# A change to a kernel

A Trainium2 kernel in raw Bass. Each change is traced through the code before it is run; then its result is given, and at the end why.

## The inputs

From the reference program:

~~~python
D_MODEL = 1024
BATCH = 1
SEQ = 256
DEPTH = 1
D_MIX = D_MODEL
GLA_HEADS = 4
GLA_DV = (D_MIX // 2) // GLA_HEADS
GLA_DK = GLA_DV // 2
GLA_LOWRANK = 16
GLA_TAU = 16.0
GLA_CHUNK = 16
ATT_HEADS = 8
ATT_HD = (D_MIX - GLA_HEADS * GLA_DV) // ATT_HEADS
DILATIONS = ((128, 1), (512, 4), (2048, 16))
ATT_BLOCK = 128
N_GROUPS = 4
EXPERTS_PER_GROUP = 8
N_EXPERTS = N_GROUPS * EXPERTS_PER_GROUP
TOP_K = 2
D_FF_EXPERT = 512
MOE_BLOCK = 128
EPS = 1e-6
GLA_QK = GLA_HEADS * GLA_DK
GLA_V = GLA_HEADS * GLA_DV
ATT_W = ATT_HEADS * ATT_HD
IN_SIZES = (GLA_QK, GLA_QK, GLA_V, GLA_V, GLA_LOWRANK, ATT_W, ATT_W, ATT_W)
IN_SPLITS = tuple(sum(IN_SIZES[:i + 1]) for i in range(len(IN_SIZES) - 1))
IN_COLS = sum(IN_SIZES)
CTX_LEN = 256
GRID_W = 64
CHUNK = 64
HG_DK = 128
HG_HEADS = D_MODEL // HG_DK
HG_DV = D_MODEL // HG_HEADS
HG_FDIM = HG_HEADS * HG_DK
HG_VDIM = HG_HEADS * HG_DV
ML_HEADS = 4
ML_DV = D_MODEL // ML_HEADS
ML_DK = ML_DV // 2
ML_QKDIM = ML_HEADS * ML_DK
def setup_inputs(seed=0):
    out = dict(first_inputs(seed))
    for name, value in second_inputs(seed + 1).items():
        if name != "x":
            out[name + "_2"] = value
    return out
def setup_inputs(seed=0):
    import zlib
    import numpy as np
    out = dict(_drawn_inputs(seed))
    spreads = {}
    factors = {'router_group_b': 6.566,
     'router_expert_b': 3.429,
     'ctx_2': 2.771,
     'b_ada_2': 2.693,
     'norm1_g_2': 8.0,
     'norm2_g_2': 11.787,
     'hg_lb_logits_2': 6.852,
     'hg_norm_g_2': 8.0,
     'ml_conv_b_2': 64.0,
     'ml_norm_g_2': 44.694,
     'b_group_2': 20.003,
     'b_router_2': 46.504,
     'final_norm_g_2': 7.995,
     'ml_conv_w_2': 6.702}
    for name, (base, spread) in spreads.items():
        noise = np.random.default_rng([zlib.crc32(name.encode()), seed]).standard_normal(out[name].shape)
        drawn = base * np.exp(spread * noise) if base else spread * noise
        out[name] = jnp.asarray(drawn.astype(out[name].dtype))
    for name, factor in factors.items():
        out[name] = (out[name] * factor).astype(out[name].dtype)
    return out
~~~

## The kernel

This version passes the check below. Parts that the changes do not touch are left out, as marked.

~~~python
from contextlib import ExitStack, contextmanager
import concourse.bass as bass
from concourse import mybir
ALU = mybir.AluOpType
ACT = mybir.ActivationFunctionType
AX_X = mybir.AxisListType.X
F32 = mybir.dt.float32
I32 = mybir.dt.int32
U8 = mybir.dt.uint8
P = 128
D = 1024
T = 256
TT = T // P
KD = D // P
EPS = 1e-6
BANK = 512
LEVELS = (1, 2, 4, 8, 16, 32, 64)
GH, GDK, GDV, GLR = 4, 64, 128, 16
AH, AHD = 8, 64
HH, HDK, HDV = 8, 128, 128
MH, MDK, MDV = 4, 128, 256
# ... lines 22 to 24 left out
FF = 512
KF = FF // P
# ... lines 27 to 30 left out
        self.sem, self.n = sem, 0
# ... lines 32 to 38 left out
def phase(nc, tag):
    sems = []
    with ExitStack() as st:
        def sb(name, shape, dt=F32):
            return st.enter_context(nc.sbuf_tensor(tag + name, shape, dt))
        def sem(name):
            sems.append(nc.alloc_semaphore(tag + name))
            return sems[-1]
# ... lines 47 to 54 left out
    c.ring = sb("weight_ring", [P, 6, KD * FF])
# ... lines 56 to 69 left out
    c.ps = stack.enter_context(nc.psum_tensor("ps", [P, 8, BANK], F32))
# ... lines 71 to 82 left out
    c.S = c.states[:, 0:2 * D].rearrange("p (d n) -> p d n", d=2)
# ... lines 84 to 116 left out
def load_one(c, sp, sems, u, which, W, e=None, third=None):
    e = bass.ds(u, 1) if e is None else e
    slot = 3 * u + which
    if which == 2:
        src = W[2][0, e].rearrange("o (p k) f -> p o (k f)", k=KF)
    else:
        src = W[which][0, e].rearrange("o (p k) f -> p o (k f)", k=KD)
    dst = c.ring[:, slot, :] if u < 2 else third[:, which, :]
    sp.dma_start(dst.rearrange("p (o n) -> p o n", o=1), src).then_inc(sems[slot], 16)
# ... lines 126 to 130 left out
def keep_busy(c, pe, bank, n):
    for _ in range(n):
        pe.matmul(c.ps[:, bank, 0:P], c.ident[:], c.ident[:], start=True, stop=True, skip_group_check=True)
# ... lines 134 to 136 left out
def mixer1(c, t, mod):
    nc, ps, h = c.nc, c.ps, c.h
    with phase(nc, "m1_") as (st, sb, sem):
# ... lines 140 to 142 left out
        nT = sb("nT", [P, KD, T])
        sq = sb("sq", [P, D])
        gcol = sb("gcol", [P, KD])
        stat = sb("stat", [P, 2, 16])
# ... lines 147 to 151 left out
        home, at = {}, 0
# ... lines 153 to 166 left out
        cnt, add = (home[x].rearrange("p (t n) -> p t n", t=TT) for x in ("cnt", "add"))
# ... lines 168 to 194 left out
        dist, part = Mf[:, 0:T].bitcast(I32), Mf[:, T:2 * T].bitcast(I32)
# ... lines 196 to 200 left out
        s_sq, s_stat, s_rstd, s_n = sem("squares"), sem("stat"), sem("rstd"), sem("normed")
# ... lines 202 to 239 left out
        def _(sp):
# ... lines 241 to 253 left out
            W = [t[x] for x in ("expert_w1", "expert_w3", "expert_w2")]
# ... lines 255 to 317 left out
        def _(pe):
# ... lines 319 to 372 left out
            def weighted_values():
                pe.wait_ge(s_PTe, len(PT_GROUPS))
                pe.wait_ge(s_evac, NJ)
                for hh in range(4):
                    for it in range(TT):
                        for jt in range(it + 1):
                            for par in range(2):
                                a = 2 * hh + par
                                p = PT1[:, a, :] if jt else PT0[:, a, it * P:(it + 1) * P]
                                at = (hh % 2) * T + it * P
# ... lines 383 to 432 left out
            def h_transposes(g):
                tile, half = divmod(g, 2)
                for x in range(2):
                    pe.wait_ge(s_h, g + 1 + (x if g == 3 else 0))
                    for q in (2 * x, 2 * x + 1):
                        k = 4 * half + q
                        bank, at = (0, q - 2) if g == 3 and x else (g, q)
# ... lines 440 to 532 left out
        def _(act):
# ... lines 534 to 554 left out
            def take(j):
# ... lines 556 to 558 left out
                if kind == "T":
                    dst = (aqT, akT)[x][:, i, :] if x < 2 else (qT, kT)[i // 2][:, i % 2, :]
                    scale = GDK ** -0.5 if x == 2 and i < 2 else 1.0
                    ins = act.activation(dst, ps[:, bank, 0:T], ACT.Copy, scale=scale)
                elif kind == "N":
                    dst = {3: gr, 4: gv, 5: av}[x][:, i, :]
# ... lines 565 to 574 left out
            def level(l):
# ... lines 576 to 578 left out
                act.activation(d[:, :, 0, :], d[:, :, 0, :], ACT.Exp, scale=-1.0 / 16).then_inc(s_E, 1)
                act.activation(d[:, :, 1, :], d[:, :, 1, :], ACT.Exp, scale=1.0 / 16).then_inc(s_E, 1)
# ... lines 581 to 595 left out
            for g, (it, jt, half) in enumerate(PT_GROUPS):
                act.wait_ge(s_PT, g + 1)
                hs = slice(half * 4, half * 4 + 4)
                dst = PT1[:, hs, :] if jt else PT0[:, hs, it * P:(it + 1) * P]
                act.activation(dst, ps[:, g % 4, :].rearrange("p (a n) -> p a n", a=4), ACT.Copy).then_inc(s_PTe, 1)
# ... lines 601 to 604 left out
            act.activation(mpart[:], ps[:, 7, :], ACT.Copy).then_inc(s_mptk, 1)
# ... lines 606 to 614 left out
            for b in range(2):
                act.wait_ge(s_pv, b + 1)
                act.activation(catA[:, 2 * b:2 * b + 2, :].rearrange("p k n -> p (k n)"), ps[:, 4 + b, :], ACT.Copy).then_inc(s_pvtk, 1)
# ... lines 618 to 624 left out
            for tt in range(TT):
                act.activation(cjunk, xc[:, tt, :].rearrange("p (x n) -> p x n", x=2), ACT.Square,
                               accum_out=hstat[:, 0, 4 + tt:5 + tt]).then_inc(s_csq, 1)
                if tt == 0:
                    act.wait_ge(s_csq, 1)
            for tt in range(TT):
                act.wait_ge(s_ctr, tt + 1)
                act.activation(catG[:, :, tt * P:(tt + 1) * P], ps[:, 2 + tt, :].rearrange("p (k n) -> p k n", k=4), ACT.Copy).then_inc(s_cT, 1)
            act.wait_ge(s_crs, 2)
            for tt in range(TT):
                act.activation(xc[:, tt, :], xc[:, tt, :], ACT.Copy, scale=hstat[:, 1, 6 + tt:7 + tt]).then_inc(s_cxn, 1)
            def squares(g):
                tile, half = divmod(g, 2)
                act.wait_ge(s_h, g + 1 + (g == 3))
                act.activation(hjunk[tile][:, half * 512:half * 512 + 512], h[:, tile, half * 512:half * 512 + 512], ACT.Square,
                               accum_out=hstat[:, 0, g:g + 1]).then_inc(s_hsq, 1)
            def take_hT(g):
# ... lines 642 to 644 left out
                act.activation(hT[:, 4 * half:4 * half + ks, tile * P:(tile + 1) * P], ps[:, g, 0:ks * P].rearrange("p (k n) -> p k n", k=ks),
                               ACT.Copy).then_inc(s_hca, 1)
# ... lines 647 to 655 left out
        def _(dve):
# ... lines 657 to 661 left out
            dve.tensor_tensor_reduce(sq[:], h[:, 0, :], h[:, 0, :], 1.0, 0.0, ALU.mult, ALU.add, stat[:, 0, 0:1]).then_inc(s_sq, 1)
            dve.wait_ge(s_sq, 2)
            dve.tensor_scalar(stat[:, 0, 0:TT], stat[:, 0, 0:TT], 1.0 / D, EPS, ALU.mult, ALU.add).then_inc(s_stat, 1)
            dve.wait_ge(s_rstd, 1)
            dve.tensor_scalar(n[:, 0, :], h[:, 0, :], stat[:, 1, 0:1], None, ALU.mult).then_inc(s_n, 1)
# ... lines 667 to 710 left out
            def shift(it):
                s, w = ((S0[:], P), (S1, T))[it]
                link(dve.tensor_reduce(amax[:, it, :], s, AX_X, ALU.max))
                dve.tensor_tensor(s, s, amax[:, it, :][:, :, None].to_broadcast([P, AH, w]), ALU.subtract).then_inc(s_sub, 1)
            def weights(it):
# ... lines 716 to 720 left out
                dve.tensor_tensor(s, s, den[:, it, :][:, :, None].to_broadcast([P, AH, w]), ALU.mult).then_inc(s_P, 1)
# ... lines 722 to 775 left out
            dve.tensor_scalar(stat[:, 0, 0:8], stat[:, 0, 0:8], 1.0 / GDV, EPS, ALU.mult, ALU.add).then_inc(s_ostat, 1)
# ... lines 777 to 796 left out
def context(c, t, sb, sem, nT, sq, wide):
    ps = c.ps
# ... lines 799 to 809 left out
        for at, what, r in {"mk": [(s + 2, "mk_tr", 0)], "mv": [(s + 2, "C", 0), (s + 3, "C", 1)], "hv": [],
                            "hf": [(s + 2, "hf_tr", 0), (s + 2, "hf_tr", 1), (s + 3, "states", 0), (s + 3, "states", 1)]}[kind]:
# ... lines 812 to 814 left out
    nth, used = {}, {6: 0, 7: 0}
# ... lines 816 to 824 left out
    half = c.ctx_w
# ... lines 826 to 829 left out
    V = big[:].rearrange("p (t d) -> p t d", t=TT)
# ... lines 831 to 836 left out
    XW = T + 2
# ... lines 838 to 856 left out
    s_xt, s_n, s_raw, s_g, s_mv, s_rows = (sem("ctx_" + a) for a in ("x_tr", "nT", "raw", "gates", "moved", "rows_in"))
    s_az, s_ln, s_mend, s_ex = (sem("ctx_" + a) for a in ("az", "ln", "mend", "row_exp"))
    s_fill, s_take = {b: sem(f"ctx_bank{b}_filled") for b in (6, 7)}, {b: sem(f"ctx_bank{b}_taken") for b in (6, 7)}
# ... lines 860 to 888 left out
    def act_rows(act):
        act.wait_ge(s_gm, 2)
        for b in range(4):
            act.wait_ge(s_xt, b + 1)
            for k in (2 * b, 2 * b + 1):
                ins = act.activation(nT[:, k, :], ps[:, b, (k % 2) * T:(k % 2 + 1) * T], ACT.Identity,
                                     scale=mcol[:, 0, k:k + 1], bias=c.modc[:, 1, k:k + 1])
            ins.then_inc(s_n, 1)
    def act_gates(act):
# ... lines 898 to 901 left out
        act.activation(LI, ps[0:MH, 6, :].rearrange("p (d n) -> p d n", d=2), ACT.Copy).then_inc(s_rows, 1)
        act.activation(LF, ps[0:MH, 7, :].rearrange("p (d n) -> p d n", d=2), ACT.Copy).then_inc(s_rows, 1)
# ... lines 904 to 916 left out
    def pe_bank(pe, what, g, r, b):
        if nth[what, g, r, b] > 1:
            pe.wait_ge(s_take[b], nth[what, g, r, b] - 1)
        return ps[:, b, :]
    def pe_early(pe, i, last=False):
        for what, g, r in late if last else early[i]:
            a = units[g][1]
            if what == "gate_cols":
                pe.wait_ge(s_ex, 2)
                o = pe_bank(pe, what, g, r, 6)
                for tile in range(TT):
                    for d in range(2):
                        at = (tile * 2 + d) * MH
                        mm = pe.matmul(o[:, at:at + MH], LF[:, d, tile * P:(tile + 1) * P], c.ident[0:MH, 0:MH], start=True, stop=True)
                mm.then_inc(s_fill[6], 1)
            elif what in ("mk_tr", "hf_tr"):
# ... lines 933 to 939 left out
                for h2 in range(2):
                    for tile in range(TT):
                        at = (h2 * TT + tile) * P
                        mm = pe.transpose(o[:, at:at + P], src[:, h2, tile * P:(tile + 1) * P], c.ident[:])
                mm.then_inc(s_fill[b], 1)
            elif what == "C":
                for b in (6, 7):
                    pe.wait_ge(s_take[b], nth["proj", g, 0, b])
                at = (2 * a + r) * P
# ... lines 949 to 953 left out
            else:
                h0 = 4 * (a % 2) + 2 * r
                b = 6 + r
                pe.wait_ge(s_take[b], nth["hf_tr", g, r, b])
# ... lines 958 to 963 left out
    def pe_main(pe, i):
# ... lines 965 to 986 left out
        for b in (6, 7):
# ... lines 988 to 994 left out
            else:
                for j in range(2):
                    for k in range(KD // 2):
                        k8, at = 4 * second + k, (2 * (b - 6) + j) * P
# ... lines 999 to 1004 left out
    def act_early(act, i, last=False):
# ... lines 1006 to 1015 left out
        for what, g, r in late if last else early[i]:
            a = units[g][1]
            if what == "hf_tr":
                act.wait_ge(s_fill[6 + r], nth[what, g, r, 6 + r])
                act.activation(kdT[r].rearrange("p x t n -> p (x t n)"), ps[:, 6 + r, :], ACT.Copy).then_inc(s_take[6 + r], 1)
            elif what == "C":
                for d in range(2):
                    act.wait_ge(s_fill[6 + d], nth[what, g, r, 6 + d])
                    act.activation(c.C[:, d, 2 * a + r, :], ps[:, 6 + d, 0:VW], ACT.Copy).then_inc(s_take[6 + d], 1)
            elif what == "states":
                d, h0 = a // 2, 4 * (a % 2) + 2 * r
                act.wait_ge(s_fill[6 + r], nth[what, g, r, 6 + r])
                act.activation(c.S[:, d, h0 * P:(h0 + 2) * P], ps[:, 6 + r, 0:2 * P], ACT.Copy).then_inc(s_take[6 + r], 1)
# ... lines 1029 to 1032 left out
    def act_main(act, i):
# ... lines 1034 to 1046 left out
        for j in range(2):
# ... lines 1048 to 1061 left out
            ins.then_inc(s_take[b], 1)
    def dve_start(dve):
        link = lambda ins: c.vch(dve, ins)
        link(dve.memset(Vm[:, :, :, MDV:VW], 1.0))
        dve.memset(Xc, 0.0).then_inc(s_pad, 1)
    def dve_step(dve, i):
        link = lambda ins: c.vch(dve, ins)
        rev = lambda v, d: v[:, ::-1] if d else v
        if i == 1:
# ... lines 1071 to 1076 left out
            dve.tensor_tensor(lbl[:], lbl[:], lbm[:, :, None, :].to_broadcast([P, 2, 2, HH]), ALU.subtract).then_inc(s_lb, 1)
        if i == 2:
# ... lines 1079 to 1085 left out
            link(dve.tensor_reduce(mend[:, :, 0], LI, AX_X, ALU.max))
# ... lines 1087 to 1096 left out
        for what, g, r in early[i]:
            if what == "gate_cols":
                dve.wait_ge(s_fill[6], nth[what, g, r, 6])
                dve.tensor_copy(gcols[:].rearrange("p t d a -> p (t d a)"), ps[:, 6, 0:16]).then_inc(s_take[6], 1)
                dve.wait_ge(s_take[6], nth[what, g, r, 6])
            elif what == "mk_tr":
                dve.wait_ge(s_fill[7], nth[what, g, r, 7])
                for tile in range(TT):
                    for d in range(2):
                        ins = dve.tensor_tensor(kw[:, d, tile, 256 * g:256 * g + 256].rearrange("p (a n) -> p a n", a=2),
                                                ps[:, 7, :].rearrange("p (a t n) -> p a t n", a=2, t=TT)[:, :, tile, :],
                                                gcols[:, tile, d, 2 * g:2 * g + 2][:, :, None].to_broadcast([P, 2, P]), ALU.mult)
                ins.then_inc(s_take[7], 1)
# ... lines 1110 to 1113 left out
        if i in at_step and unit(at_step[i])[1] and units[unit(at_step[i])[0]][0] in ("mk", "hf"):
            g = unit(at_step[i])[0]
            kind, a = units[g]
            for j in range(2):
                dve.wait_ge(s_take[6 + j], nth["proj", g, 0, 6 + j])
            if kind == "mk":
                for j in range(2):
                    ch = 2 * a + j
                    src, dst = Xc[:, j * XW:j * XW + T + 4], Kc[g][:, j, :]
                    link(dve.tensor_scalar(dst, src[:, 0:T], cw[:, 0, ch:ch + 1], cb[:, ch:ch + 1], ALU.mult, ALU.add))
                    for w in range(1, CONV_W):
                        ins = dve.scalar_tensor_tensor(dst, src[:, w:w + T], cw[:, w, ch:ch + 1], dst, ALU.mult, ALU.add)
# ... lines 1126 to 1128 left out
            else:
# ... lines 1130 to 1134 left out
                for r in range(2):
                    for j in range(2):
                        f, h1 = Fb[r][:, j, 1:T + 1], 4 * (a % 2) + 2 * r + j
                        link(dve.tensor_scalar(f, f, c.oml[:, d, h1:h1 + 1], c.lb[:, d, h1:h1 + 1], ALU.mult, ALU.add))
                        fs = f[:, ::-1] if d == 0 else f
                        link(dve.tensor_tensor_scan(fs, fs, c.ones[:, 0:1].to_broadcast([P, T]), 1.0, ALU.mult, ALU.mult))
# ... lines 1141 to 1146 stand in the diff
    x.pe_transposes, x.pe_gates, x.pe_moves, x.pe_early, x.pe_main = pe_transposes, pe_gates, pe_moves, pe_early, pe_main
    x.dve_start, x.dve_step = dve_start, dve_step
    return x
def moe(c, t, w, last):
    nc, ps, h = c.nc, c.ps, c.h
    with phase(nc, w["tag"]) as (st, sb, sem):
# ... lines 1153 to 1158 left out
        if mod is not None:
            gate_m = sb("gate_m", [P, 256])
        if last:
            free = h[:].rearrange("p t d -> p (t d)")
            wide, frow = free[:, 0:D].rearrange("p (v n) -> p v n", v=8), free[:, D:2 * D]
            srow, wrow = (free[:, a:a + 2 * T].rearrange("p (a n) -> p a n", a=2) for a in (0, 2 * T))
            cmp = frow[0:1, 0:(MAXBLK - NE) * NE].rearrange("p (b e) -> p b e", e=NE)
            tri = c.mask_x[:].rearrange("p l n -> p (l n)").bitcast(F32)[:, 0:P]
            GwT = c.wg[:].rearrange("p k n -> p (k n)")
            fifth = sb("fifth_down", [P, KD * FF])
        else:
            wide, frow = sb("wide", [P, 8, P]), sb("final_row", [P, D])
# ... lines 1171 to 1175 left out
        if SETS == 3:
            nT, sq = third[:, 1, 0:KD * T].rearrange("p (k n) -> p k n", k=KD), third[:, 0, 0:D]
        else:
            nT = sb("nT", [P, KD, T])
            sq = sb("sq", [P, D])
        stat = sb("stat", [P, 2, 4])
        part = sb("stat_part", [P, TT, 2])
# ... lines 1183 to 1196 left out
        both = sb("both", [P, TT, NE])
# ... lines 1198 to 1219 left out
        g = sb("g", [P, KF, 32])
        gT = sb("gT", [P, KF, 32])
        y = sb("y", [P, 256])
        x = context(c, t, sb, sem, nT, sq, wide) if "context" in w else None
        s_frow, s_frt, s_fr, s_gm = sem("final_row_in"), sem("final_row_spread"), sem("final_row_ready"), sem("gate_in")
        s_first, s_uph, s_tot = [sem(f"first_half_in{j}") for j in range(2)], sem("half_up_done"), sem("totals_done")
        s_sq, s_stat, s_rstd, s_n = sem("squares"), sem("stat"), sem("rstd"), sem("normed")
        s_tr, s_nTa, s_nTd, s_lg, s_lgtk = sem("tr"), sem("nT_even"), sem("nT_odd"), sem("lg_done"), sem("lg_taken")
        s_gd, s_ge, s_vd, s_ve, s_iota, s_ie = (sem(x) for x in ("gdiff", "gexp", "vdiff", "vexp", "iota", "iota_experts"))
        s_hot, s_pos, s_slot, s_rows, s_rtk = (sem(x) for x in ("hot", "pos_done", "slots", "rows_done", "rows_taken"))
        s_table = sem("block_table")
# ... lines 1231 to 1236 stand in the diff
        ONCE = SETS == 2
        ROW_AT = 5
        DOWNS = len(downs) - ONCE
# ... lines 1240 to 1246 left out
        s_up, s_gather, s_comb, s_xm, s_down = (sem(x) for x in (
            "up_done", "gather_done", "combine_done", "x_scaled", "down_done"))
        s_silu, s_xg, s_y = sem("silu_done"), sem("x_transposed"), sem("y_taken")
# ... lines 1250 to 1255 stand in the diff
        acc = lambda tt, a, b: ps[:, a:b, tt * 256:(tt + 1) * 256]
        def count(eng):
            eng.wait_ge(s_table, 1)
# ... lines 1259 to 1261 left out
        def _(sp):
            def load_down(i):
                e = bass.ds(i, 1)
                sp.dma_start(downs[down_at(i)].rearrange("p (o n) -> p o n", o=1),
                             W[2][0, e].rearrange("o (p k) f -> p o (k f)", k=KF)).then_inc(s_w2[down_at(i)], 16)
            def load_expert(i):
                u, e, done = i % SETS, bass.ds(i, 1), i - SETS + 1
                if done == 1:
                    for half in range(2):
                        sp.wait_ge((s_uph, s_up)[half], 1)
                        cs = slice(half * KD * FF // 2, (half + 1) * KD * FF // 2)
                        for which in range(2):
                            sp.dma_start(c.ring[:, which, cs].rearrange("p (o n) -> p o n", o=1),
                                         W[which][0, e].rearrange("o (p k) f -> p o (k f)", k=KD)[:, :, cs]).then_inc((s_first, sems)[half][which], 16)
                else:
                    sp.wait_ge(s_up, done)
                    load_one(c, sp, sems, u, 0, W, e, third)
                    load_one(c, sp, sems, u, 1, W, e, third)
                later = next_down(i - SETS) if SETS == 2 else i if i >= DOWNS else None
                if later is not None:
# ... lines 1282 to 1286 left out
            if mod is not None:
                for m in range(4):
                    at = 5 * D + m * 256
                    sp.dma_start(gate_m[32 * m:32 * m + 32, :], row_view(mod, at, at + 256, 32)).then_inc(s_gm, 16)
            if not last:
                sp.dma_start(frow[:], t[w["fg"]].rearrange("(o d) -> o d", o=1).to_broadcast([P, D])).then_inc(s_frow, 16)
            for i in range(SETS, STATIC):
                load_expert(i)
                if x is not None:
                    x.sp_step(sp, i)
            def load_last(u, e, done):
                sp.wait_ge(s_up, done)
                for half in range(2):
                    cs = slice(half * KD * FF // 2, (half + 1) * KD * FF // 2)
                    for which in range(2):
# ... lines 1302 to 1308 stand in the diff
                sp.load(er, eid_i[0:1, bass.ds(i, 1)])
                return bass.ds(sp.snap(er), 1)
            with sp.Fori(0, pairs) as q:
                for u in range(2):
                    load_last(u, expert_of(2 * q + (STATIC + u)), 2 * q + (STATIC + u - 1))
# ... lines 1314 to 1320 stand in the diff
                sp.wait_ge(s_up, 2 * pairs + STATIC)
                for p in (0, 1, 3):
                    m2_load(c, sp, t, p)
                sp.wait_ge(s_down, 2 * pairs + STATIC)
                m2_load(c, sp, t, 2)
        @block.gpsimd
        def _(pool):
# ... lines 1328 to 1336 left out
            if x is not None:
                x.pool_start(pool)
            if last:
                pool.wait_ge(s_stat, 1)
                pool.tensor_tensor(stat[:, 1, 0:TT], stat[:, 0, 0:TT], c.neg_half[:, 0:TT], ALU.pow).then_inc(s_rstd, 1)
                return
            pool.wait_ge(s_sum, 4)
            link(pool.tensor_tensor(stat[:, 0, 0:TT], part[:, :, 0], part[:, :, 1], ALU.add))
            link(pool.tensor_scalar(c.rowb[:, 0:TT], stat[:, 0, 0:TT], 1.0 / D, EPS, ALU.mult, ALU.add))
            link(pool.tensor_scalar(stat[:, 1, 2:4], c.rowb[:, 0:TT], EPS, None, ALU.mult))
            pool.wait_ge(s_out, 2)
            link(pool.tensor_scalar(stat[:, 0, 2:4], stat[:, 0, 2:4], 1.0 / D, None, ALU.mult))
            link(pool.tensor_tensor(stat[:, 1, 2:4], stat[:, 1, 2:4], stat[:, 0, 2:4], ALU.add))
            link(pool.tensor_tensor(c.hsq[:], stat[:, 1, 2:4], c.neg_half[:, 0:TT], ALU.pow))
        @block.tensor
        def _(pe):
# ... lines 1353 to 1357 left out
            if x is not None:
                x.pe_transposes(pe)
                keep_busy(c, pe, 7, 11)
            else:
                residual()
                keep_busy(c, pe, 7, 4)
# ... lines 1364 to 1375 left out
            def combine():
                for tt in range(TT):
                    for m in range(4):
                        r = slice(32 * m, 32 * m + 32)
# ... lines 1380 to 1385 left out
            keep_busy(c, pe, 7, 4)
            def expert(i, q, u, looped=False):
                here = c.ring[:, 3 * u:3 * u + 3, :] if u < 2 else third[:]
                w13 = here[:, 0:2, :].rearrange("p w (k f) -> p w k f", k=KD)
                known = isinstance(i, int)
                down = down_at(i) if known else u
                w2 = downs[down].rearrange("p (k f) -> p k f", k=KF)
                pe.wait_ge(s_xT, i + 1)
                pe.wait_ge(s_g, i + 1)
                for k in range(KD):
                    if known and k == 0:
# ... lines 1397 to 1401 left out
                    elif looped and k == 0:
                        pe.wait_ge(s_w1[u], 16 * q + (16 * (LOOPED // SETS) + 16))
                        pe.wait_ge(s_w3[u], 16 * q + (16 * (LOOPED // SETS) + 16))
                    elif not known and not looped and k % 4 == 0:
                        if k == 0:
# ... lines 1407 to 1412 stand in the diff
                        mm = pe.matmul(ps[32 * j:32 * j + 32, 4, 0:256].rearrange("p (w f) -> p w f", w=2),
                                       xT[:, k, :], w13[:, :, k, j * P:(j + 1) * P],
                                       start=(k == 0), stop=(k == KD - 1))
                    if known and i == 0 and k == KD // 2 - 1:
                        mm.then_inc(s_uph, 1)
                mm.then_inc(s_up, 1)
                first, second = known and i == 0, known and i == 1
                if first:
                    if x is not None:
                        x.pe_taken(pe)
                        residual()
                elif x is not None and known:
# ... lines 1425 to 1428 left out
                if not first:
                    pe.wait_ge(s_Gw, i + 1)
                    combine()
                    if x is not None and known and not second:
                        x.pe_main(pe, i)
                pe.wait_ge(s_gT, i + 1)
                pe.wait_ge(s_xg, i + 2)
                if looped:
                    pe.wait_ge(s_w2[down], 16 * q + 16 * down_nth(LOOPED + u))
# ... lines 1438 to 1443 stand in the diff
                mm.then_inc(s_down, 1)
                if first:
                    pe.wait_ge(s_slot, 1)
                    for v in range(8):
                        mm = pe.transpose(ps[:, 6 + v // 4, (v % 4) * P:(v % 4 + 1) * P], wide[:, v, :], c.ident[:])
                    mm.then_inc(s_rows, 1)
                if x is not None and second:
# ... lines 1451 to 1454 left out
                if last and known and i == ROW_AT:
# ... lines 1456 to 1458 left out
                    for half in range(2):
                        pe.matmul(ps[:, 6 + half, :], c.ones[0:1, :], frow[0:1, 512 * half:512 * half + 512], start=True, stop=True).then_inc(s_frt, 1)
            for i in range(STATIC if x is not None else LOOPED):
                expert(i, i // SETS, i % SETS)
            if x is None:
                with pe.Fori(0, (STATIC - LOOPED) // SETS) as q:
# ... lines 1465 to 1470 stand in the diff
            pe.wait_ge(s_Gw, 2 * pairs + (STATIC + 1))
            pe.wait_ge(s_y, 2 * pairs + (STATIC + 1))
            combine()
            if not last:
                keep_busy(c, pe, 5, 26)
        @block.scalar
        def _(act):
            for tt in range(TT):
                act.activation(n[:, tt, :], h[:, tt, :], ACT.Copy, scale=c.hsq[:, tt:tt + 1]).then_inc(s_n, 1)
            act.wait_ge(s_gd, 1)
            act.activation(gtmp[:], gtmp[:], ACT.Exp).then_inc(s_ge, 1)
            if x is not None:
# ... lines 1483 to 1485 left out
            gated = ACT.Silu if x is None else ACT.Sigmoid
            act.activation(act_g[:], c.ones[:], gated).then_inc(s_y, 1)
            def expert(i):
                known = isinstance(i, int)
# ... lines 1490 to 1493 left out
                if x is not None and known:
                    x.act_early(act, i)
                def take_y():
                    act.wait_ge(s_down, i + 1)
                    act.wait_ge(s_comb, i + 1)
                    act.activation(y[:], ps[:, 5, 0:256], ACT.Copy).then_inc(s_y, 1)
                second = known and i == 1
                if x is not None and second:
                    take_y()
                    x.act_gates(act)
                if x is not None and known:
                    x.act_main(act, i)
                if mod is None and not second:
                    take_y()
                if last and known and i == ROW_AT - 1:
                    act.wait_ge(s_table, 1)
                    act.dma_start(frow[0:1, :], t[w["fg"]].rearrange("(o d) -> o d", o=1)).then_inc(s_frow, 16)
                if last and known and i == ROW_AT:
                    act.wait_ge(s_frt, 2)
                    for half in range(2):
                        act.activation(frow[:, 512 * half:512 * half + 512], ps[:, 6 + half, :], ACT.Copy).then_inc(s_fr, 1)
            for i in range(STATIC):
                expert(i)
            pairs = count(act)
            with act.Fori(0, pairs) as q:
                for u in range(2):
                    expert(2 * q + (STATIC + u))
# ... lines 1521 to 1527 stand in the diff
                        act.wait_ge(s_end, 2)
                    for tt in range(TT):
                        at = 4 * tt + 2 * x2
                        act.activation(nT[:, at:at + 2, :], acc(tt, 2 - 2 * x2, 4 - 2 * x2), ACT.Square,
                                       accum_out=part[:, tt, x2:x2 + 1]).then_inc(s_sum, 1)
                act.wait_ge(s_end, 4)
                act.activation(n[:, 1, :], h[:, 1, :], ACT.Square, accum_out=stat[:, 0, 3:4]).then_inc(s_out, 1)
        @block.vector
        def _(dve):
            link = lambda ins: c.vch(dve, ins)
            by_k = lambda v: v[:, 1, :, None].to_broadcast([P, KD, SLOTS])
            def take_x(j):
# ... lines 1540 to 1542 left out
                if mod is None:
# ... lines 1544 to 1558 left out
            wide_of = lambda x, m: x[:, :, None].to_broadcast([P, TT, m])
            row_of = lambda x, m: x[:, None, 0:m].to_broadcast([P, TT, m])
            def below(dst, vals, bound, m):
                for tt in range(TT):
                    ins = dve.scalar_tensor_tensor(dst[:, tt, :], vals[:, tt, :], bound(tt), ies[:, 0:m], ALU.is_lt, ALU.add)
                return ins
            def at_index(dst, idx, base):
                for tt in range(TT):
                    ins = dve.scalar_tensor_tensor(dst[:, tt, :], ies[:], idx[:, tt:tt + 1], base[:, tt, :], ALU.is_equal, ALU.add)
                return ins
            link(dve.tensor_reduce(gm[:], gl, AX_X, ALU.max))
            link(below(gtmp, gl, lambda tt: gm[:, tt:tt + 1], NG))
            link(dve.tensor_reduce(gidx[:], gtmp[:], AX_X, ALU.min))
# ... lines 1572 to 1575 left out
            link(dve.tensor_tensor(by_group(em), by_group(el), ghot[:].rearrange("p t g -> p (t g)")[:, :, None].to_broadcast([P, TT * NG, EPG]), ALU.add))
# ... lines 1577 to 1659 left out
            def expert(i):
# ... lines 1661 to 1664 left out
                if x is not None:
                    step(1, dve.tensor_tensor(act_g[:], act_g[:], ps[:, 4, 0:P], ALU.mult))
                spread = lambda v: v.rearrange("p (s k) -> p k s", k=KF)
# ... lines 1668 to 1691 left out
                if x is not None and isinstance(i, int):
# ... lines 1693 to 1695 left out
                if mod is not None:
                    dve.wait_ge(s_down, i + 1)
                    dve.tensor_tensor(y[:], ps[:, 5, 0:256], gate_m[:], ALU.mult).then_inc(s_y, 1)
            if mod is not None:
# ... lines 1700 to 1707 left out
            by_m = lambda ap: ap.rearrange("p (m n) -> p m n", m=4)
            if not last:
                dve.wait_ge(s_frow, 16)
                for m in range(4):
                    cs = slice(m * 256, m * 256 + 256)
                    if m == 2:
                        dve.wait_ge(s_sum, 2)
                    dve.tensor_tensor(h[:, :, cs], ps[:, m, :].rearrange("p (t n) -> p t n", t=TT),
                                      frow[:, None, cs].to_broadcast([P, TT, 256]), ALU.mult).then_inc(s_end, 1)
# ... lines 1717 to 1734 stand in the diff
M2_PIECES = [("w_in_2", a) for a in (O_HQ, O_HQ + 512, O_HF, O_HF + 512, O_HF + 1024, O_HF + 1536, O_HV, O_HV + 512, O_HG, O_HG + 512,
                                     O_MQ, O_MQ + 512, O_MV, O_MV + 512, O_MG, O_MG + 512, O_P11, O_P12, O_P11 + 512, O_P12 + 512)] + \
            [(w, a) for w in ("w_branch_a_2", "w_branch_b_2", "w_out_2") for a in (0, 512)] + \
            [("w_ada_2", a) for a in (3 * D, 3 * D + 512, 4 * D, 4 * D + 512, 2 * D, 2 * D + 512, 5 * D, 5 * D + 512)]
# ... lines 1739 to 1745 left out
def mixer2(c, t, mod):
    nc, ps, h = c.nc, c.ps, c.h
    with phase(nc, "m2_") as (st, sb, sem):
# ... lines 1749 to 1753 left out
        S, C, mctx, lb, oml = c.S, c.C, c.mctx, c.lb, c.oml
        by_k = lambda v: v.rearrange("p (k n) -> p k n", k=KD)
        nT, nTp = by_k(c.three[:, 2, 0:KD * T]), by_k(c.three[:, 2, KD * T:])
# ... lines 1757 to 1761 left out
        s4, s5 = c.ring[:, 4, :], c.ring[:, 5, :]
# ... lines 1763 to 1772 left out
        V = Vb.rearrange("p (t d) -> p t d", t=TT)
# ... lines 1774 to 1777 left out
        X = FT[:, 0:8 * PADW].rearrange("p (a n) -> p a n", a=8)
        QK = FT[:, 2080:4128].rearrange("p (a n) -> p a n", a=8)
# ... lines 1780 to 1809 left out
        stat = sb("stat", [P, 2, 16])
# ... lines 1811 to 1846 left out
        def queries_of(l, x, tile):
            L = 2 ** (l - 1)
            at = Qm[:, 0, x, tile * P:(tile + 1) * P]
# ... lines 1850 to 1860 left out
        def used(p):
# ... lines 1862 to 1878 left out
        def _(sp):
            for p in M2_ISSUE:
                sp.wait_ge(*used(M2_BEFORE[p]))
                m2_load(c, sp, t, p)
            W = [t[x] for x in ("w_gate_2", "w_up_2", "w_down_2")]
# ... lines 1884 to 1892 left out
            sp.dma_start(c.states[:, 0:KD * FF].rearrange("p (o n) -> p o n", o=1),
                         W[2][0, bass.ds(3, 1)].rearrange("o (p k) f -> p o (k f)", k=KF)).then_inc(c.s_e2[9], 16)
# ... lines 1895 to 1900 left out
        def _(pool):
# ... lines 1902 to 1925 left out
            pool.tensor_copy(nTp[:].rearrange("p k (q r) -> p k q r", r=ROWS),
                             nT[:].rearrange("p k (r q) -> p k q r", r=ROWS)).then_inc(s_nTp, 1)
# ... lines 1928 to 1938 left out
            pool.tensor_tensor(stat[:, 1, :], stat[:, 0, :], c.neg_half[:], ALU.pow).then_inc(s_yr, 1)
# ... lines 1940 to 1965 left out
            pool.tensor_copy(shw, c.eshift[:, 0, :][:, :, None].to_broadcast([P, KD, P])).then_inc(s_shw, 1)
# ... lines 1967 to 1975 left out
            pool.tensor_tensor(rw, rw, c.egain[:, 0, :][:, :, None].to_broadcast([P, KD, RW]), ALU.mult).then_inc(s_rwg, 1)
            pool.wait_ge(s_hsq, 4)
            pool.tensor_tensor(stat[:, 1, 0:TT], stat[:, 0, 0:4:2], stat[:, 0, 1:4:2], ALU.add).then_inc(s_hrs, 1)
            pool.wait_ge(s_hrs, 1)
            pool.tensor_scalar(stat[:, 1, 0:TT], stat[:, 1, 0:TT], 1.0 / D, EPS, ALU.mult, ALU.add).then_inc(s_hrs, 1)
            pool.wait_ge(s_hrs, 2)
            pool.tensor_tensor(c.hsq[:], stat[:, 1, 0:TT], c.neg_half[:, 0:TT], ALU.pow).then_inc(s_hrs, 1)
            pool.wait_ge(s_hrs, 3)
        @block.tensor
        def _(pe):
            for tt in range(TT):
                pe.wait_ge((s_n, s_n1)[tt], 1)
                for k in range(KD):
                    at = (2 * (k % 2) + tt) * P
# ... lines 1990 to 2122 left out
            for q, src in enumerate((LI, az, LF)):
                for tile in range(TT):
                    for d in range(2):
                        at = ((q * TT + tile) * 2 + d) * MH
# ... lines 2127 to 2230 left out
            router((6, 7), slice(P, T)).then_inc(s_part, 1)
# ... lines 2232 to 2238 left out
        def _(act):
            act.activation(n[:, 1, :], h[:, 1, :], ACT.Copy, scale=c.hsq[:, 1:2]).then_inc(s_n1, 1)
            act.wait_ge(s_gm, 2)
            for b in (0, 2):
                act.wait_ge(s_tr, b + 1)
                for k in (2 * b, 2 * b + 1):
                    act.activation(nT[:, k, :], ps[:, b, (k % 2) * T:(k % 2 + 1) * T], ACT.Identity,
                                   scale=mcol[:, 0, k:k + 1], bias=c.modc[:, 0, k:k + 1]).then_inc(s_nTa, 1)
            act.wait_ge(s_n, 1)
            act.wait_ge(s_r1, 1)
            for tt in range(TT):
                act.activation(h[:, tt, :], h[:, tt, :], ACT.Copy, scale=c.rowb[:, tt:tt + 1]).then_inc(s_hsc, 1)
# ... lines 2251 to 2253 left out
            def take_ada(b, bank):
                act.wait_ge(s_as, b + 1)
                act.activation(ada_rows, ps[:, bank, :], ACT.Copy).then_inc(s_atk, 1)
                act.wait_ge(s_atk, b + 1)
            def first_keys(j):
                d, a = divmod(j, HH)
                act.wait_ge(s_f, 2 * j + 2)
                act.activation(K1[:, a, d::2], K[:, d, a, d::2], ACT.Copy).then_inc(s_km, 1)
# ... lines 2262 to 2264 left out
            for j in range(2 * HH):
# ... lines 2266 to 2269 left out
                act.activation(K[:, d, a, :], z, ACT.Sigmoid, scale=-1.0, bias=nbT[:, 1 + d, a:a + 1]).then_inc(s_ptk, 1)
# ... lines 2271 to 2297 left out
            act.activation(LI, ps[0:MH, 0, :].rearrange("p (d n) -> p d n", d=2), ACT.Copy).then_inc(s_rows, 1)
# ... lines 2299 to 2321 left out
            def take_filler(f):
# ... lines 2323 to 2325 left out
                if i < 4:
                    at = 4 * (i // 2) + j
# ... lines 2328 to 2359 left out
            def squares(g):
                half, tile = divmod(g, 2)
                at = 2 * tile + half
                act.activation(junk[:, g * 512:g * 512 + 512], h[:, tile, half * 512:half * 512 + 512], ACT.Square,
                               accum_out=stat[:, 0, at:at + 1]).then_inc(s_hsq, 1)
# ... lines 2365 to 2375 left out
        def _(dve):
# ... lines 2377 to 2397 left out
            def totals(d, l):
# ... lines 2399 to 2401 left out
                else:
                    at = d * HH * T + HH * (T // 2 - 2 * m)
# ... lines 2404 to 2422 left out
            def scale(l):
# ... lines 2424 to 2439 left out
            def tokens(j):
# ... lines 2441 to 2444 left out
                cs = slice((q % 2) * 512, (q % 2) * 512 + 512)
                dst = V[:, tile, cs] if j < 4 else gate_in[:, tile, cs]
# ... lines 2447 to 2509 left out
            def conv(j):
                dve.wait_ge(s_xtk, j + 1)
                src, dst = X[:, j], QK[:, j, :]
# ... lines 2513 to 2557 left out
            def values(j):
# ... lines 2559 to 2562 left out
                if j < 4:
                    dst = Vm[:, tile, 2 * q:2 * q + 2, 0:MDV]
                    dve.tensor_tensor(dst, ps[:, j % 4, :].rearrange("p (a n) -> p a n", a=2),
                                      bv[:, q % 2, :].rearrange("p (a n) -> p a n", a=2), ALU.add).then_inc(s_vtk, 1)
                else:
                    dst = gate_m[:, tile, (q - 2) * 512:(q - 2) * 512 + 512]
# ... lines 2569 to 2595 left out
            for m, (d, a) in enumerate(munits):
# ... lines 2597 to 2612 left out
                for tile in range(TT):
# ... lines 2614 to 2619 left out
                    dst = y_m[:, tile, a * MDV:(a + 1) * MDV]
# ... lines 2621 to 2636 left out
            for tile in range(TT):
                for a in range(MH):
                    hv = slice(a * MDV, (a + 1) * MDV)
# ... lines 2640 to 2662 left out
            for half in range(2):
                cs = slice(half * 512, half * 512 + 512)
# ... lines 2665 to 2670 left out
            for x in range(2):
                part, cs = slice(256 * x, 256 * x + 256), slice(512 + 256 * x, 768 + 256 * x)
# ... lines 2673 to 2684 left out
def two_blocks(nc, t, mod):
    with ExitStack() as stack:
        c = setup(nc, stack)
        with ExitStack() as st:
# ... lines 2689 to 2696 left out
            c.three = st.enter_context(nc.sbuf_tensor("expert_set_2", [P, 3, KD * FF], F32))
# ... lines 2698 to 2721 left out
~~~

## The check

Each version is built for the chip and then run in the instruction-level simulator with its race detector on. The run must end, and the outputs must be finite and agree with the reference within bounds. A version can fail by a data race, a semaphore race, a deadlock, NaN or inf, wrong values, a read of memory that it has not written, or a refusal by the build. The simulator fills memory that was never written with NaN and refuses most reads of bytes that still belong to an earlier tile.

## Change 1, to the kernel above

~~~diff
--- before.py
+++ after.py
@@ -1141,6 +1141,10 @@
                         beside = Fb[r][:, j, 2:T + 2] if d == 0 else Fb[r][:, j, 0:T]
                         ins = dve.scalar_tensor_tensor(K[r][:, j, :], K[r][:, j, :], c.oml[:, d, h1:h1 + 1], beside, ALU.mult, ALU.mult)
                     ins.then_inc(s_kd, 1)
+    def pe_ended(pe):
+        for b in (6, 7):
+            pe.wait_ge(s_take[b], used[b])
+    x.pe_ended = pe_ended
     x.sp_step, x.pool_start = sp_step, pool_start
     x.pe_taken, x.act_gates = pe_taken, act_gates
     x.act_rows, x.act_early, x.act_main = act_rows, act_early, act_main
@@ -1231,6 +1235,7 @@
         sems = w["sems"]
         s_w1, s_w3, s_w2 = sems[0:3 * SETS:3], sems[1:3 * SETS:3], sems[2:3 * SETS:3] + sems[3 * SETS:]
         s_half = [sem(f"second_half_in{j}") for j in range(4)]
+        s_dhalf = [sem(f"second_down_half_in{j}") for j in range(2)]
         downs = [c.ring[:, 2, :], c.ring[:, 5, :]] + ([third[:, 2, :]] if SETS == 3 else []) + [c.states[:, 0:KD * FF]]
         if last:
             downs.append(fifth[:])
@@ -1250,6 +1255,7 @@
         s_g, s_gT, s_Gt, s_xT, s_Gw = (sem(x) for x in ("g_ready", "gT_ready", "Gt_ready", "xT_ready", "Gw_ready"))
         s_vo = sem("vector_order")
         s_sum, s_end = sem("end_squares"), sem("end_rows")
+        s_end1, s_rowed = sem("end_rows_second"), sem("end_gain")
         s_out = sem("out_done")
         VO = 5 if x is None else 6
         W = [t[w[x]] for x in ("w1", "w3", "w2")]
@@ -1302,7 +1308,10 @@
                         sp.dma_start(c.ring[:, 3 * u + which, cs].rearrange("p (o n) -> p o n", o=1),
                                      W[which][0, e].rearrange("o (p k) f -> p o (k f)", k=KD)[:, :, cs]).then_inc((sems[3 * u + which], s_half[2 * u + which])[half], 16)
                 sp.wait_ge(s_down, done)
-                load_one(c, sp, sems, u, 2, W, e)
+                for half in range(2):
+                    cs = slice(half * KD * FF // 2, (half + 1) * KD * FF // 2)
+                    sp.dma_start(c.ring[:, 3 * u + 2, cs].rearrange("p (o n) -> p o n", o=1),
+                                 W[2][0, e].rearrange("o (p k) f -> p o (k f)", k=KF)[:, :, cs]).then_inc((sems[3 * u + 2], s_dhalf[u])[half], 16)
             pairs = count(sp)
             er = sp.alloc_register(w["tag"] + "expert")
             def expert_of(i):
@@ -1314,7 +1323,7 @@
             if last:
                 o = t["out"].rearrange("b (t p) d -> p (b t) d", p=P)
                 for tt in range(TT):
-                    sp.wait_ge(s_end, tt + 1)
+                    sp.wait_ge((s_end, s_end1)[tt], 1)
                     sp.dma_start(o[:, tt, :], n[:, tt, :]).then_inc(s_out, 16)
                 sp.wait_ge(s_out, 16 * TT)
             else:
@@ -1407,6 +1416,7 @@
                             pe.wait_ge(s_w1[u], 16 * q + (16 * TURNS + 16))
                             pe.wait_ge(s_w3[u], 16 * q + (16 * TURNS + 16))
                         else:
+                            keep_busy(c, pe, 7, 12)
                             pe.wait_ge(s_half[2 * u], 16 * q + 16)
                             pe.wait_ge(s_half[2 * u + 1], 16 * q + 16)
                     for j in range(4):
@@ -1438,6 +1448,8 @@
                 else:
                     pe.wait_ge(s_w2[down], 16 * down_nth(i) if known else 16 * q + (16 * down_uses(u) + 16))
                 for j in range(KF):
+                    if j == KF // 2 and not known and not looped:
+                        pe.wait_ge(s_dhalf[u], 16 * q + 16)
                     for m in range(4):
                         mm = pe.matmul(ps[32 * m:32 * m + 32, 5, 0:256], gT[:, j, :],
                                        w2[:, j, m * 256:(m + 1) * 256], start=(j == 0), stop=(j == KF - 1))
@@ -1465,6 +1477,10 @@
                     for u in range(SETS):
                         expert(SETS * q + (LOOPED + u), q, u, True)
             pairs = count(pe)
+            if x is None:
+                pe.wait_ge(s_fr, 2)
+            else:
+                x.pe_ended(pe)
             with pe.Fori(0, pairs) as q:
                 for u in range(2):
                     expert(2 * q + (STATIC + u), q, u)
@@ -1521,7 +1537,10 @@
             act.wait_ge(s_comb, 2 * pairs + (STATIC + 1))
             if last:
                 for tt in range(TT):
-                    act.activation(nT[:, 4 * tt:4 * tt + 3, :], acc(tt, 0, 3), ACT.Square, accum_out=part[:, tt, 0:1]).then_inc(s_sum, 1)
+                    act.activation(nT[:, 4 * tt:4 * tt + 4, :], acc(tt, 0, 4), ACT.Square, accum_out=part[:, tt, 0:1]).then_inc(s_sum, 1)
+                act.wait_ge(s_rstd, 1)
+                act.wait_ge(s_rowed, 2)
+                act.activation(n[:, 1, :], n[:, 1, :], ACT.Copy, scale=stat[:, 1, 1:2]).then_inc(s_end1, 1)
             else:
                 for x2 in range(2):
                     if x2:
@@ -1717,18 +1736,14 @@
                 dve.wait_ge(s_end, 4)
                 dve.tensor_tensor_reduce(sq[:], h[:, 0, :], h[:, 0, :], 1.0, 0.0, ALU.mult, ALU.add, stat[:, 0, 2:3]).then_inc(s_out, 1)
                 return
-            for tt in range(TT):
-                hv = sq[:, 512 * tt:512 * tt + 256]
-                link(dve.tensor_copy(hv, ps[:, 3, tt * 256:(tt + 1) * 256]))
-                dve.tensor_tensor_reduce(sq[:, 512 * tt + 256:512 * tt + 512], hv, hv, 1.0, 0.0, ALU.mult, ALU.add, part[:, tt, 1:2]).then_inc(s_sum, 1)
-            dve.wait_ge(s_sum, 4)
-            link(dve.tensor_reduce(stat[:, 0, 0:TT], part[:], AX_X, ALU.add))
-            dve.tensor_scalar(stat[:, 0, 0:TT], stat[:, 0, 0:TT], 1.0 / D, EPS, ALU.mult, ALU.add).then_inc(s_stat, 1)
-            dve.wait_ge(s_rstd, 1)
             dve.wait_ge(s_fr, 2)
             for tt in range(TT):
-                dst = n[:, tt, :]
-                dve.scalar_tensor_tensor(by_m(dst), acc(tt, 0, 4), stat[:, 1, tt:tt + 1], by_m(frow[:]), ALU.mult, ALU.mult).then_inc(s_end, 1)
+                dve.tensor_tensor(by_m(n[:, tt, :]), acc(tt, 0, 4), by_m(frow[:]), ALU.mult).then_inc(s_rowed, 1)
+            dve.wait_ge(s_sum, 2)
+            dve.tensor_scalar(stat[:, 0, 0:TT], part[:, :, 0], 1.0 / D, EPS, ALU.mult, ALU.add).then_inc(s_stat, 1)
+            dve.wait_ge(s_rstd, 1)
+            dve.wait_ge(s_rowed, 2)
+            dve.tensor_scalar(n[:, 0, :], n[:, 0, :], stat[:, 1, 0:1], None, ALU.mult).then_inc(s_end, 1)
 def m2_load(c, sp, t, p):
     name, a = M2_PIECES[p]
     load_cols(c, sp, c.s_m2, M2_AT[p] % 4, t[name], a)
~~~

### Trace

1. Hunks in order.
 - `pe_ended` waits `s_take[6]` and `s_take[7]` at `used[b]`, and is exported on `x`.
 - `s_dhalf` is two new semaphores. `s_end1` and `s_rowed` are two more.
 - `load_last` splits the down weight of `ring[:, 3u+2, :]` into two DMAs.
 - The output store waits `s_end` for tile 0 and `s_end1` for tile 1.
 - `keep_busy(c, pe, 7, 12)` enters the dynamic expert at k = 4 and writes bank 7.
 - The down matmuls wait `s_dhalf[u]` at j = 2.
 - Before the dynamic loop PE waits `s_fr` 2, or calls `pe_ended`.
 - ScalarE at the end of the last block squares banks 0 to 3 instead of 0 to 2, then scales `n[:, 1, :]`.
 - VectorE loses its bank 3 squares, multiplies banks 0 to 3 by `frow` early, then scales `n[:, 0, :]`.

2. Split down load: do the two halves match what PE reads? KD*FF = 8*512 = 4096 columns per partition, so the halves are 0:2048 and 2048:4096. The down view is `"p (k f) -> p k f", k=KF` with KF = 4 and rows of 1024, so half 0 holds j = 0, 1 and half 1 holds j = 2, 3. The new wait stands at `j == KF // 2` = 2, ahead of its four matmuls.

3. Counts of that load. For trip q and slot u, `sems[3u+2]` gets 16 and `s_dhalf[u]` gets 16. At q = 0 PE waits `s_dhalf[u]` at 16, at q = 1 at 32, at the last trip 16*pairs. `s_w2[u]` is `sems[3u+2]`, still one 16 per trip, so `16 * q + (16 * down_uses(u) + 16)` keeps its meaning. Both halves are issued after `sp.wait_ge(s_down, done)`, and expert i-2 increments `s_down` after its j = 3 matmuls, which come behind its own wait on `s_dhalf[u]`. One increment per semaphore is therefore in flight, and no wait can be met by another trip's DMA. Destination `[P, 1, 2048]` and source `[:, :, cs]` follow the form already used for w1 and w3.

4. `keep_busy` in the dynamic loop writes `ps[:, 7, 0:128]` with `start=True`. It clears written bits in bank 7 only, while the open groups stand in bank 4 (up) and banks 0 to 3 (acc), so those sums survive. Who still reads bank 7? In the last block it is ScalarE's copies `ps[:, 6 + half, :]` into `frow`, each incrementing `s_fr`. PE now waits `s_fr` at 2 before the loop. ScalarE reaches those copies in its static expert `ROW_AT` = 5, needing only `s_frt` 2, which PE has issued in its own expert 5. There is no cycle.

5. In the context block the readers of banks 6 and 7 that `nth` counts increment `s_take[b]`, and `pe_ended` waits the totals. `used` is the dictionary of `nth, used = {}, {6: 0, 7: 0}`. The lines that fill it (816 to 824) are left out, but `pe_bank` waits `nth - 1` as a number of takes, so a per-bank total would be the number of takes. ScalarE's and VectorE's takes lie in their static experts, before their dynamic loops, so no take waits on the PE loop.

6. The new arithmetic: `n = acc * frow`, then times rstd. `part[:, tt, 0:1]` now holds the sum over 4*256 = 1024 values. `stat[:, 0, 0:2] = part[:, :, 0] / D + EPS`; GpSimd waits `s_stat` 1, raises to the power and increments `s_rstd`. The values agree with the old product. Column 1 of `part` is never written in the last block, and no longer read.

7. Waits that left with the removed block: `s_sum` 4 becomes 2, with ScalarE alone incrementing it twice. `s_rstd` 1 is kept on VectorE and added on ScalarE. ScalarE's in-place scale of `n[:, 1, :]` waits `s_rowed` 2, and VectorE's scale of `n[:, 0, :]` waits the same. Each store waits a semaphore with a single producer. `nT[:, 4 * tt:4 * tt + 4, :]` stays within 8 rows of 256. The multiply has one PSUM input and one SBUF input, which is legal on VectorE.

8. When do the two engines read PSUM in the last block? ScalarE, after `act.wait_ge(s_comb, 2 * pairs + (STATIC + 1))`, runs `act.activation(nT[...], acc(tt, 0, 4), ACT.Square, ...)`: all partitions, banks 0 to 3, columns tt*256 to tt*256+255. VectorE, after `dve.wait_ge(s_fr, 2)`, runs `dve.tensor_tensor(by_m(n[:, tt, :]), acc(tt, 0, 4), by_m(frow[:]), ALU.mult)`: the same banks and partitions. `s_fr` was reached back at expert 5. VectorE's own wait for the final combine is in lines left out, but any such wait opens for both engines at the same event.

9. Is there a line that puts one after the other? VectorE waits `s_sum` only after both multiplies. ScalarE waits `s_rowed` only after both squares. No printed semaphore lies between them, so square tt = 0 and multiply tt = 0 may run together on banks 0 to 3, and so may tt = 1. Each covers 1024 elements per partition, so on a common start they overlap for most of their length.

10. Does reading against reading count? The PSUM page of the Trainium skill says that two engines on one bank and quadrant at once raise a collision, ScalarE reads against VectorE reads included, with disjoint columns making no difference and with wrong data returned to colliding readers. The old code kept apart: ScalarE squared banks 0 to 2 while VectorE took bank 3, and VectorE's product over all banks came after `dve.wait_ge(s_sum, 4)` and `s_rstd`.

11. The other branch confirms the intent. For a block that is not last, ScalarE squares `acc(tt, 2 - 2 * x2, 4 - 2 * x2)`, banks 2 and 3 first, while VectorE works on banks 0 and 1; then `act.wait_ge(s_end, 2)` and `dve.wait_ge(s_sum, 2)` make them swap. Those reads write different SBUF buffers (`nT` and `h`), so bank exclusivity is what the two waits buy. The changed branch has no such swap.

12. Weighing: the split load, the bank 7 filler, the counts and the arithmetic hold on the printed lines. The fault left is the unordered access of ScalarE and VectorE to banks 0 to 3 at the end of the last block, likely on every schedule in which both start at the final combine. The remaining doubt is whether the detector counts a read against a read. The forecast is a data race in the form of a PSUM bank conflict.

Verdict before the run: it fails with a data race (chance of passing: 36 in 100).

### Result

The version failed with a data race.

~~~text
PsumBankConflict: PSUM bank conflict (core 0): DVE READ(ps) and the earlier Activation READ(ps) both use PSUM bank 0, partitions 0-31, and nothing orders them: the earlier instruction is Activation instruction #469 and engine DVE is only synchronized with Activation instructions through #467.
Prior Instruction I-10326 : ACT Activation out=[dt.float32@expert_set_2_set+5120:[[12288, 128], [1, 1024]], dt.float32@e2_stat_part_set+2:[[4, 128], [1, 1]]] in=[dt.float32@ps_set+256:[[4096, 128], [512, 4], [1, 256]], 0, 1, 0] func=ActivationFunctionType.Square  update:S[e2_end_squares]++1
Current Instruction I-11527 : DVE TensorTensor wait:S[e2_final_row_ready]>=2 out=[dt.float32@e2_n_set:[[2048, 128], [1, 1024]]] in=[dt.float32@ps_set:[[4096, 128], [512, 4], [1, 256]], dt.float32@residual_set+1024:[[2048, 128], [1, 1024]]] op=AluOpType.mult  update:S[e2_end_gain]++1
~~~

## Trying a fix

Steps 8 to 10 found this fault. Activation #469 is the `tt = 1` square (`ps_set+256`, `e2_stat_part_set+2`); the DVE instruction is the `tt = 0` multiply, ordered only through #467. Both multiplies need `s_sum` at 2 first; moving the mean ahead too keeps them beside the power.

~~~diff
--- before.py
+++ after.py
@@ -1738,8 +1738,8 @@
                 return
             dve.wait_ge(s_fr, 2)
+            dve.wait_ge(s_sum, 2)
+            dve.tensor_scalar(stat[:, 0, 0:TT], part[:, :, 0], 1.0 / D, EPS, ALU.mult, ALU.add).then_inc(s_stat, 1)
             for tt in range(TT):
                 dve.tensor_tensor(by_m(n[:, tt, :]), acc(tt, 0, 4), by_m(frow[:]), ALU.mult).then_inc(s_rowed, 1)
-            dve.wait_ge(s_sum, 2)
-            dve.tensor_scalar(stat[:, 0, 0:TT], part[:, :, 0], 1.0 / D, EPS, ALU.mult, ALU.add).then_inc(s_stat, 1)
             dve.wait_ge(s_rstd, 1)
             dve.wait_ge(s_rowed, 2)
~~~

ScalarE increments `s_sum` when each square completes, so at 2 both PSUM reads are over before either multiply starts. ScalarE waits for `s_rstd` and `s_rowed` only after its squares, so no cycle arises. The moved mean reads `part` and writes `stat`, which the multiplies do not touch. No count changes. What remains is a second fault hidden behind the first, perhaps in the filler or the final scaling; that risk looks small. Chance of passing: 89 in 100.

The patched version passed the check.

The run confirms that the new order removes the conflict; no hunk was tested alone, and the patched version was not run on a chip. The patch cures the fault. Each square and each product reads banks 0 to 3, so as they are written no square may overlap a product. "Both multiplies need `s_sum` at 2 first" is still too strong: the products could go first, or the squares and products could be split by banks and swapped as in the other branch. The patch gives up the squares' overlap with the products, and keeps the products beside GpSimd's power.

## Why change 1 failed

The rule comes from the Trainium skill's PSUM page and from the message: two engines must not use one bank and quadrant at once, read against read included. Before the change, different banks and then `dve.wait_ge(s_sum, 4)` kept the two engines apart. The page measured ScalarE reads against VectorE reads raising the collision, mostly with wrong data, so a chip overlapping them would be harmed (not run).

The trace in hindsight. Steps 8 and 9 decided it, and step 10 supplied the read-against-read rule. Step 11 found a swap that would separate the banks without putting every square before every product; here it would need the squares and the products split by banks. One reason in step 3 is too broad: expert i-2 has its own wait on `s_dhalf[u]` only from q = 1 on, since at q = 0 it is an expert from before the dynamic loop, which the condition `not known and not looped` excludes; nothing has yet been added to `s_dhalf[u]` then, so the count still holds. The doubt in step 12, whether a read counts against a read, is settled: the checker reports it. Step 4's answer on who still reads bank 7 and step 5's `used` rested partly on left-out lines; step 8 noted a left-out VectorE wait. The patched version keeps the split load, the bank 7 filler and `pe_ended`, so the simulator accepts those together.

To carry over. When a change lets two of TensorE, ScalarE and VectorE use the same PSUM bank and 32-partition quadrant, look for a wait that orders the two accesses, even if both only read and their columns differ.
